# A change to a kernel

A Trainium2 kernel in raw Bass. Each change is traced through the code before it is run; then its result is given, and at the end why.

## The inputs

From the reference program:

~~~python
D_MODEL = 1024
BATCH = 1
SEQ = 256
DEPTH = 2
N_MIXERS = 4
GRID_W = 64
CONV_K = 5
NORM_EPS = 1e-6
GDN_HEADS = 8
GDN_DK = 128
GDN_DV = 128
GDN_CHUNK = 64
GDN_QK = GDN_HEADS * GDN_DK
GDN_V = GDN_HEADS * GDN_DV
GDN_CONV_CH = 2 * GDN_QK + GDN_V
GDN_IN = GDN_CONV_CH + GDN_V + 4 * GDN_HEADS
SSD_INNER = 2 * D_MODEL
SSD_HEADDIM = 64
SSD_HEADS = SSD_INNER // SSD_HEADDIM
SSD_GROUPS = 4
SSD_STATE = 128
SSD_CHUNK = 64
SSD_BC = SSD_GROUPS * SSD_STATE
SSD_CONV_CH = SSD_INNER + 2 * SSD_BC
SSD_IN = SSD_INNER + SSD_CONV_CH + 2 * SSD_HEADS
SWA_HEADS = 16
SWA_KV_HEADS = 4
SWA_HEADDIM = 64
SWA_WINDOW = 128
SWA_IN = (SWA_HEADS + 2 * SWA_KV_HEADS) * SWA_HEADDIM
SWA_OUT = SWA_HEADS * SWA_HEADDIM
ROPE_THETA = 10000.0
NA_HEADS = 16
NA_HEADDIM = 64
NA_ROWS = 8
NA_COLS = 16
NA_WIDTH = NA_HEADS * NA_HEADDIM
NA_IN = 3 * NA_WIDTH
PEER_HEADS = 8
PEER_NKEYS = 128
PEER_EXPERTS = PEER_NKEYS * PEER_NKEYS
PEER_QDIM = 256
PEER_HALF = PEER_QDIM // 2
PEER_TOPK = 16
~~~

The reference program's inputs, by name, type and shape:

~~~text
x: float32 [1, 256, 1024]
norm_mix: float32 [2, 1024]
norm_ffn: float32 [2, 1024]
norm_final: float32 [1024]
gdn_w_in: float32 [1, 1024, 4128]
gdn_conv: float32 [1, 5, 3072]
gdn_a_log: float32 [1, 2, 8]
gdn_dt_bias: float32 [1, 2, 8]
gdn_norm: float32 [1, 128]
gdn_w_out: float32 [1, 1024, 1024]
ssd_w_in: float32 [1, 1024, 5184]
ssd_conv: float32 [1, 5, 3072]
ssd_conv_b: float32 [1, 3072]
ssd_a_log: float32 [1, 2, 32]
ssd_dt_bias: float32 [1, 2, 32]
ssd_d: float32 [1, 32]
ssd_norm: float32 [1, 2048]
ssd_w_out: float32 [1, 2048, 1024]
swa_w_in: float32 [0, 1024, 1536]
swa_sink: float32 [0, 16]
swa_w_out: float32 [0, 1024, 1024]
na_w_in: float32 [0, 1024, 3072]
na_rpb: float32 [0, 16, 15, 31]
na_w_out: float32 [0, 1024, 1024]
peer_w_q: float32 [2, 1024, 2048]
peer_keys: float32 [2, 8, 2, 128, 128]
peer_u: float32 [2, 16384, 1024]
peer_v: float32 [2, 16384, 1024]
~~~

## The kernel

This version passes the check below. Parts that the changes do not touch are left out, as marked.

~~~python
from contextlib import ExitStack
import numpy as np
import concourse.bass as bass
from concourse import mybir
F32 = mybir.dt.float32
F32R = mybir.dt.float32r
U32 = mybir.dt.uint32
ALU = mybir.AluOpType
ACT = mybir.ActivationFunctionType
AX = mybir.AxisListType
P = 128
D = 1024
KD = D // P
T = 256
NT = T // P
# ... lines 16 to 22 left out
SH = 32
SP_ = 64
SG = 4
SR = SH // SG
SI = SH * SP_
SX = SI // P
SC = SX + 2 * SG
# ... lines 30 to 33 left out
RING = 4
SPLIT = 4
# ... lines 36 to 38 left out
    rows = [j == i, j <= i, j >= i, j < i, j > i, np.ones((P, P)), np.broadcast_to(i, (P, P))]
    levels = []
    for flip in (False, True):
        for level in range(LEVELS):
            b = 1 << level
            hi, lo = (j, i) if flip else (i, j)
            levels.append((hi // b % 2 == 1) & (lo // b == hi // b - 1))
    return [np.stack([np.asarray(r, np.float32) for r in m], axis=1) for m in (rows, levels)]
C_EYE, C_UPI, C_LOI, C_UPS, C_LOS, C_ONE, C_IOTA, C_ALL = range(8)
def weight_stream(a):
    order = []
    for hf in range(2):
        order += [(("gz", hf, k), a["gdn_z"][hf, k]) for k in range(KD // 2)]
    order += [(("gq", m), a["gdn_qkv"][m]) for m in range(GC)]
    order += [(("go", k), a["gdn_out"][k]) for k in range(GH)]
    tables = []
    def peer(lyr):
        run = [(("pq", lyr, m), a["peer_wq"][lyr, m]) for m in range(HP)]
# ... lines 57 to 65 stand in the diff
def hybrid_encoder(nc, a, out):
    order, at, tables = weight_stream(a)
    ctx = ExitStack()
    with ctx:
        def sb(name, shape, dt=F32):
            return ctx.enter_context(nc.sbuf_tensor(name, shape, dt))
        def sem(name):
            return ctx.enter_context(nc.semaphore(name))
        PS = [ctx.enter_context(nc.psum_tensor(f"bank{i}", [P, 512], F32)) for i in range(8)]
        def cutter(tensor, size):
            at_column = [0]
            def take(*shape, dt=None):
                n = int(np.prod(shape))
                v = tensor[:, at_column[0]:at_column[0] + n]
                at_column[0] += n
                assert at_column[0] <= size, at_column
                if dt is not None:
                    v = v.bitcast(dt)
# ... lines 84 to 92 left out
        x_sb = sb("x_sb", [P, NT, D])
        hT = [sb("hT_" + s, [P, KD, T], F32R) for s in ("hi", "lo")]
        ring = sb("ring", [P, RING, D])
        w_part = [sb("w_" + s, [P, SPLIT, D // 2], F32R) for s in ("hi", "lo")]
        p_ag = [sb("p_ag_" + s, [P, 2, T], F32R) for s in ("hi", "lo")]
        const = sb("const", [P, C_ALL, P])
        arena = sb("arena", [P, P * T])
        work = sb("work", [P, 2304])
        small = sb("small", [P, 1660])
        h_tok = arena[:, 14336:14336 + NT * D].rearrange("p (t d) -> p t d", t=NT)
        h_junk = arena[:, 18432:18432 + D]
        last_gain = ring[:, 0, :]
# ... lines 105 to 110 left out
        norm_w = tiny(4, KD)
# ... lines 112 to 120 left out
        g_wg = take(KD, 4 * GH)
# ... lines 122 to 145 left out
        s_conv = tiny(SC, TAPS)
        s_cbias = tiny(SC)
        s_wg = work[:, 0:KD * 2 * SH].rearrange("p (k c) -> p k c", k=KD)
        s_bias, s_alog, s_nega, s_D = tiny(2 * SH), tiny(2 * SH), tiny(2 * SH), tiny(SH)
        s_dt, s_da, s_ac, s_nac = (tiny(NT, 2 * SH) for _ in range(4))
        over_g = cutter(g_scratch, 512)
        s_z, s_mx, s_ab = (over_g(NT, 2 * SH) for _ in range(3))
        s_ss, s_ms, s_root, s_inv, s_new, s_rstd = (tiny(NT, SG) for _ in range(6))
        take = cutter(arena, P * T)
        s_feat = take(SC, T)
        s_tok = take(NT, SI)
        s_siluz = take(NT, SI)
        s_y = take(NT, SI)
        s_skip = take(NT, SI)
        s_CB = take(SG, NT, 3, P)
# ... lines 161 to 165 left out
        s_gain = arena[:, 25600:25600 + SI]
# ... lines 167 to 172 left out
        p_hot = flat(p_qT, "h t").rearrange("p (h k) -> p h k", h=NT * PH)
        p_top = take(NT, HP, TOPK)
        p_idx = take(NT, HP, TOPK, dt=U32)
        p_idxf = take(NT, HP, TOPK)
        p_best = take(NT * PH, TOPK)
        p_pos = take(NT * PH, TOPK, dt=U32)
        p_ab = take(2, NT * PH, TOPK, dt=U32)
        p_abf = take(2, NT * PH, TOPK)
        p_key = take(2, NT * PH, TOPK)
        p_gate = take(NT * PH, TOPK)
        p_sum, p_rsum = take(NT * PH), take(NT * PH)
        p_map = arena[:, :].rearrange("p (i t) -> p i t", i=P)
        take = cutter(work, 2304)
        p_T = take(3, T)
        p_A = take(8, P)
        p_B = [flat(v[:, :, :], "s t").rearrange("p (s d) -> p s d", s=4) for v in p_ag]
        p_minus = g_scratch[:, 0:T]
# ... lines 190 to 196 stand in the diff
        landed = [sem(f"unit_landed{i}") for i in range(RING)]
        hi_ready, lo_ready = sem("hi_ready"), sem("lo_ready")
        half_used = sem("half_used")
        dve_chain = sem("dve_chain")
        n_sq, n_mean, n_rooted, n_h, n_hTps, n_hT = (sem("n_" + s) for s in (
            "squares", "mean", "root", "h", "hT_psum", "hT"))
        row_hi, row_lo, picks, n_hTlo, oT_lo, keys_loaded, s_wg_loaded = sem("row_hi"), sem("row_lo"), sem("picks"), sem("n_hT_lo"), sem("oT_lo"), sem("keys_loaded"), sem("s_wg_loaded")
        x_added = sem("x_added")
        oT_psum, oT_ready, o_ready = sem("oT_psum"), sem("oT_ready"), sem("o_ready")
        SEM = {s: sem(s) for s in (
            "g_gate_ps g_zs g_pads g_padded g_conved g_silued g_gateb g_gact g_gexp g_gg g_betas g_cum g_cumsb g_exps "
            "g_tokps g_toksb g_sqsum g_mean g_root g_qk g_backps g_backsb g_bc g_dexp g_logE g_E g_kq g_KE g_A g_P g_mask g_Yps g_Y "
            "g_Zps g_TT g_Tps g_T g_kS g_U0 g_vn0 g_S1ps g_S1 g_RQ g_v1 g_int g_U1 g_vn1 g_Ops g_O g_osum g_omean g_oroot g_gz "
            "s_gate_ps s_gateb s_gexp s_pads s_mv s_yg s_zs s_padded s_conved s_silued s_gact s_sp s_da s_cum s_nac s_tokps s_toksb s_skip "
            "s_cbps s_cb s_cbl s_bc s_d s_e s_off s_m s_yps s_y s_ss s_mean s_root "
            "p_qps p_q p_sps p_s p_top p_ex p_exd p_key p_Tps p_Tsb p_hot p_hotS p_hotB p_dist p_sq p_mapps p_map p_mul p_gelu p_gated p_ag_hi p_ag "
            "finished stored").split()}
# ... lines 214 to 216 left out
        def _(sp):
            sp.dma_start(x_sb[:, :, :], a["x"]).then_inc(x_loaded, 16)
            def load_unit(n):
                if n >= RING:
                    sp.wait_ge(lo_ready, 2 * (n - RING + 1))
                sp.dma_start(ring[:, n % RING, :], order[n][1]).then_inc(landed[n % RING], 16)
            def load_tables(lyr):
                n0 = tables[lyr]
                U, V = a["peer_u"][lyr], a["peer_v"][lyr]
                def one(k, table, i, it=0, tiles=0):
                    sp.wait_ge(lo_ready, it * 8 + 2 * (n0 + k - RING + 1))
                    src = table[bass.ds(it * tiles + i, 1)].rearrange("a p c -> p (a c)") if tiles else table[i]
                    sp.dma_start(ring[:, (n0 + k) % RING, :], src).then_inc(landed[(n0 + k) % RING], 16)
# ... lines 230 to 244 left out
            while n < len(order):
                if order[n] is None:
# ... lines 247 to 251 left out
            sp.wait_ge(half_used, 2 * len(order))
# ... lines 253 to 257 left out
        def _(pe):
            def mm(o, w, r, first=True, last=True):
                return pe.matmul(o, w, r, start=first, stop=last)
            def part_mm(o, w, r, first, last):
                mm(o, w(0), r(0), first, False)
                mm(o, w(0), r(1), False, False)
                return mm(o, w(1), r(0), False, last)
            def half(n, hf, it=0, step=0):
                pe.wait_ge(lo_ready, it * step + (2 * n + hf + 1))
                return (2 * n + hf) % SPLIT
            def turn_h(i):
                pe.wait_ge(n_h, 2 * (i + 1))
                for b in range(4):
                    for kk in range(2):
                        for t in range(NT):
                            k = 2 * b + kk
                            last = pe.transpose(PS[b][:, (2 * kk + t) * P:(2 * kk + t + 1) * P],
                                                h_tok[:, t, k * P:(k + 1) * P], ident)
                    last.then_inc(n_hTps, 1)
            def await_h(fresh, k):
                if fresh is not None:
                    pe.wait_ge(n_hTlo, KD * fresh + k + 1)
            def by_token(name, bank, fresh=None):
                for q in range(KD // 2):
                    for kk in range(2):
                        k = 2 * q + kk
                        s = half(at[(*name, q)], kk)
                        await_h(fresh, k)
                        for t in range(NT):
                            last = part_mm(PS[bank + t][:, :], lambda p: hT[p][:, k, t * P:(t + 1) * P],
                                           lambda p: w_part[p][:, s, :], k == 0, k == KD - 1)
                        last.then_inc(half_used, 1)
            def columns(o, n, it=0, step=0, fresh=None):
                for hf in range(2):
                    s = half(n, hf, it, step)
                    for kk in range(KD // 2):
                        k = KD // 2 * hf + kk
                        await_h(fresh, k)
                        last = part_mm(o, lambda p: w_part[p][:, s, kk * P:(kk + 1) * P],
                                       lambda p: hT[p][:, k, :], k == 0, k == KD - 1)
                    last.then_inc(half_used, 1)
            def rows_of(n, src, first, last_one, it=0, step=0):
                for hf in range(2):
                    s = half(n, hf, it, step)
                    for t in range(NT):
                        last = part_mm(PS[4 + 2 * t + hf][:, :], lambda p: src(p, t),
                                       lambda p: w_part[p][:, s, :], first, last_one)
                    last.then_inc(half_used, 1)
            def by_channel(name, bank, fresh=None):
                columns(PS[bank][:, 0:T], at[name], fresh=fresh)
            def out_row(name, k, tiles):
                rows_of(at[(name, k)], lambda p, t: hT[p][:, k % KD, t * P:(t + 1) * P], k == 0, k == tiles - 1)
            def spread_row(bank, h, heads):
                w = pick[0:heads, h:h + 1].to_broadcast([heads, P])
                mm(bank[:, :], w, row[0][0:heads, :], True, False)
                return mm(bank[:, :], w, row[1][0:heads, :], False, True)
            def gate_logits(o, wg, k, t):
                mm(o, hT[0][:, k, t * P:(t + 1) * P].bitcast(F32), wg[:, k, :], k == 0, False)
                return mm(o, hT[1][:, k, t * P:(t + 1) * P].bitcast(F32), wg[:, k, :], False, k == KD - 1)
            def gdn():
                for hf in range(2):
                    by_token(("gz", hf), 4 + 2 * hf, None if hf else 0)
                pe.wait_ge(small_loaded, 16 * N_SMALL)
                for t in range(NT):
                    for k in range(KD):
# ... lines 323 to 450 left out
                for c in range(NT):
                    for hg in range(2):
                        for e in range(4):
                            o = PS[4 + 2 * c + hg][:, e * P:(e + 1) * P]
                            f, r = system(0, 4 * hg + e, c), system(1, 4 * hg + e, c)
                            mm(o, g_tok[:, c, 4 * hg + e, :], g_vn[:, f, :], True, False)
                            last = mm(o, g_PTb[:, 4 * hg + e, c, :], g_vn[:, r, :], False, True)
                        last.then_inc(SEM["g_Ops"], 1)
                for t in range(NT):
                    pe.wait_ge(o_ready, t + 1)
                    for b in range(4):
                        for kk in range(2):
                            last = pe.transpose(PS[b][:, (2 * kk + t) * P:(2 * kk + t + 1) * P],
                                                g_o[:, t * GH + 2 * b + kk, :], ident)
                        if t == NT - 1:
                            last.then_inc(oT_psum, 1)
                pe.wait_ge(oT_lo, 4)
# ... lines 468 to 477 stand in the diff
                        last = gate_logits(PS[2][:, t * 64:(t + 1) * 64], s_wg, k, t)
# ... lines 479 to 486 stand in the diff
                        for e in range(2):
                            last = pe.transpose(PS[4 + gi % 4][:, (2 * t + e) * P:(2 * t + e + 1) * P],
                                                s_feat[:, 2 * gi + e, t * P:(t + 1) * P], ident)
                    last.then_inc(SEM["s_tokps"], 1)
                for m in range(SC):
                    if m >= 2:
                        pe.wait_ge(SEM["s_padded"], m - 1)
                    by_channel(("sx", m), m % 2)
                    if m >= 3 and m % 2 and (m - 3) // 2 < SX // 2:
                        turn_tok((m - 3) // 2)
                pe.wait_ge(SEM["s_da"], 1)
                f, r = slice(0, SH), slice(SH, 2 * SH)
                mm(PS[3][:, 0:32], upper, s_da[:, 0, f])
                mm(PS[3][:, 64:96], ones, s_da[:, 0, f], True, False)
                mm(PS[3][:, 64:96], upper, s_da[:, 1, f], False, True)
                mm(PS[3][:, 96:128], lower, s_da[:, 1, r])
                mm(PS[3][:, 32:64], ones, s_da[:, 1, r], True, False)
                mm(PS[3][:, 32:64], lower, s_da[:, 0, r], False, True)
                mm(PS[2][0:SH, 0:P], s_da[:, 0, f], upper)
                mm(PS[2][0:SH, P:2 * P], s_da[:, 0, f], ones, True, False)
                mm(PS[2][0:SH, P:2 * P], s_da[:, 1, f], upper, False, True)
                mm(PS[2][0:SH, 2 * P:3 * P], s_da[:, 1, r], ones, True, False)
                mm(PS[2][0:SH, 2 * P:3 * P], s_da[:, 0, r], lower, False, True)
                mm(PS[2][0:SH, 3 * P:4 * P], s_da[:, 1, r], lower).then_inc(SEM["s_cum"], 1)
                pe.wait_ge(SEM["s_silued"], SC)
                pe.wait_ge(SEM["s_toksb"], SX // 2)
                for g in range(SG):
                    if g >= 2:
                        pe.wait_ge(SEM["s_cb"], g - 1)
                    for st in range(NT):
                        last = mm(PS[6 + g % 2][:, st * T:(st + 1) * T], s_feat[:, SX + g, st * P:(st + 1) * P],
                                  s_feat[:, SX + SG + g, :])
                    last.then_inc(SEM["s_cbps"], 1)
                pe.wait_ge(picks, 2)
                pe.wait_ge(row_lo, 2)
                pe.wait_ge(SEM["s_nac"], 1)
                pe.wait_ge(SEM["s_padded"], SC)
                def spread(h):
                    if h >= 2:
                        pe.wait_ge(SEM["s_e"], h - 1)
                    spread_row(PS[h % 2], h, SH).then_inc(SEM["s_bc"], 1)
                def y_head(h):
                    g, b = h // SR, 2 + 2 * (h // SR % 2)
                    if h % SR == 0 and g >= 2:
                        pe.wait_ge(SEM["s_y"], 2 * (g - 1))
                    pe.wait_ge(SEM["s_m"], h + 1)
                    o = slice(h % SR * SP_, (h % SR + 1) * SP_)
                    x0, x1 = (s_tok[:, t, h * SP_:(h + 1) * SP_] for t in range(NT))
                    mm(PS[b][:, o], s_M[:, h % 2, 0, 0, :], x0, True, False)
# ... lines 536 to 543 stand in the diff
                y_head(SH - 1)
                def turn_y(gi):
                    pe.wait_ge(o_ready, 2 + NT * (gi // 2 + 1))
                    if gi >= 4:
                        pe.wait_ge(oT_lo, 4 + gi - 3)
                    for kk in range(2):
                        for t in range(NT):
                            k = 2 * gi + kk
                            last = pe.transpose(PS[gi % 4][:, (2 * kk + t) * P:(2 * kk + t + 1) * P],
                                                s_y[:, t, k * P:(k + 1) * P], ident)
                    last.then_inc(oT_psum, 1)
                for gi in range(4):
                    turn_y(gi)
                for k in range(SX):
                    if k % 2 == 0:
                        pe.wait_ge(oT_lo, 4 + k // 2 + 1)
                    out_row("so", k, SX)
                    if k % 2 and k // 2 + 4 < SX // 2:
# ... lines 562 to 642 left out
        def _(dve):
# ... lines 644 to 663 left out
            def norm(i):
                norm_stats(i)
                for t in range(NT):
                    dve.tensor_scalar(h_tok[:, t, :], x_sb[:, t, :], n_rstd[:, t:t + 1], None, ALU.mult).then_inc(n_h, 1)
                for k in range(KD):
                    if k % 2 == 0:
                        dve.wait_ge(n_hT, KD * i + k + 2)
                    dve.scalar_tensor_tensor(hT[1][:, k, :], PS[k // 2][:, (k % 2) * T:(k % 2 + 1) * T], norm_w[:, i, k:k + 1],
                                             hT[0][:, k, :].bitcast(F32), ALU.mult, ALU.subtract).then_inc(n_hTlo, 1)
            def rest_of_rows(i, heads):
                dve.wait_ge(row_hi, i + 1)
                dve.tensor_tensor(row[1][0:heads, :], PS[2][0:heads, :], row[0][0:heads, :].bitcast(F32),
                                  ALU.subtract).then_inc(row_lo, 1)
            def rest_of_oT(base, gi):
                dve.wait_ge(oT_ready, base + gi + 1)
                b = gi % 4
                dve.tensor_tensor(hT[1][:, 2 * b:2 * b + 2, :], PS[b][:, :].rearrange("p (e t) -> p e t", e=2),
# ... lines 681 to 690 stand in the diff
                    for hf in range(2):
                        v = x_sb[:, t, hf * 512:(hf + 1) * 512]
                        dve.tensor_tensor(v, PS[4 + 2 * t + hf][:, :], v, ALU.add).then_inc(x_added, 1)
            def conv(m, pad, acc, taps, padded, conved, silued):
                dve.wait_ge(padded, m + 1)
                if m >= 4:
                    dve.wait_ge(silued, m - 3)
                o = acc[:, m % 4, :]
                link(dve.tensor_scalar(o, pad[:, m % 4, 0:T], taps[:, m, 0:1], None, ALU.mult))
                for j in range(1, TAPS):
                    ins = dve.scalar_tensor_tensor(o, pad[:, m % 4, j:j + T], taps[:, m, j:j + 1], o, ALU.mult, ALU.add)
                    if j < TAPS - 1:
                        link(ins)
                    else:
                        ins.then_inc(conved, 1)
            def gdn():
                link(dve.memset(flat(g_pad, "s w"), 0.0))
# ... lines 708 to 728 left out
                dve.tensor_tensor(flat(g_gt, "t c"), PS[3][:, 32:64], flat(g_gc, "t c"), ALU.subtract).then_inc(SEM["g_cumsb"], 1)
# ... lines 730 to 743 left out
                def decay(h):
                    dve.wait_ge(SEM["g_bc"], h + 1)
                    tmp = g_tmp[:, 2 * (h % 2):2 * (h % 2) + 2, :]
                    for c in range(NT):
                        lo = slice(c * P, (c + 1) * P)
                        dve.tensor_scalar(g_E[:, h, lo], PS[h % 2][:, lo], g_gc[:, c, h:h + 1], 0.0, ALU.subtract, ALU.min)
                        last = dve.tensor_scalar(tmp[:, c, :], PS[h % 2][:, T + c * P:T + (c + 1) * P],
                                                 g_gc[:, c, GH + h:GH + h + 1], 0.0, ALU.subtract, ALU.min)
# ... lines 752 to 774 left out
                for n in range(LEVELS * GB):
# ... lines 776 to 779 left out
                    if level == 0:
                        dve.wait_ge(SEM["g_Yps"], n + 1)
                        dve.tensor_tensor(Tb, rows(ident, 4), bank(n % 2), ALU.subtract).then_inc(SEM["g_T"], 1)
                        dve.tensor_tensor(TTb, rows(ident, 4), g_mask[:, 4 * (n % 2):4 * (n % 2) + 4, :],
                                          ALU.subtract).then_inc(SEM["g_TT"], 1)
                        continue
                    dve.wait_ge(SEM["g_Zps"], n - GB + 1)
                    dve.tensor_tensor(TTb, TTb, bank(6 + n % 2), ALU.subtract).then_inc(SEM["g_TT"], 1)
# ... lines 788 to 798 left out
                for q4 in range(4):
# ... lines 800 to 804 left out
                    dve.tensor_tensor(vp, g_tok[:, c, 2 * GH + h0:2 * GH + h0 + 4, :], vp, ALU.subtract).then_inc(SEM["g_v1"], 1)
# ... lines 806 to 830 left out
                residual(at[("go", GH - 1)])
            def ssd():
# ... lines 833 to 846 left out
                for m in range(SC):
# ... lines 848 to 853 left out
                rest_of_rows(1, SH)
                for g in range(SG):
# ... lines 856 to 862 left out
                    last.then_inc(SEM["s_cb"], 1)
                dve.wait_ge(SEM["s_cb"], SG)
                def decay(h):
# ... lines 866 to 868 left out
                    for st in range(NT):
                        for d in range(2):
                            last = dve.tensor_scalar(s_E[:, h % 2, st, d, :], PS[h % 2][:, d * T + st * P:d * T + (st + 1) * P],
                                                     s_ac[:, st, d * SH + h:d * SH + h + 1], 0.0, ALU.subtract, ALU.min)
                    last.then_inc(SEM["s_d"], 1)
                def weigh(h):
                    g = h // SR
                    dve.wait_ge(SEM["s_e"], h + 1)
                    if h >= 2:
                        dve.wait_ge(SEM["s_yps"], h - 1)
                    for st in range(NT):
                        for d in range(2):
                            last = dve.scalar_tensor_tensor(
                                s_M[:, h % 2, st, d, :], s_CB[:, g, st, d, :], s_dt[:, st, d * SH + h:d * SH + h + 1],
                                s_E[:, h % 2, st, d, :], ALU.mult, ALU.mult)
                    last.then_inc(SEM["s_mv"], 1)
                def group_out(g):
                    for lt in range(NT):
                        dve.wait_ge(SEM["s_yps"], SR * (g + 1))
                        v = slice(g * 512, (g + 1) * 512)
# ... lines 889 to 905 stand in the diff
                dve.wait_ge(SEM["s_root"], 1)
                polish(s_ms, s_root, s_inv, s_new, s_rstd)
                dve.wait_ge(gain_loaded, 16)
                for g in range(SG):
                    for t in range(NT):
                        v = s_y[:, t, g * 512:(g + 1) * 512]
                        dve.scalar_tensor_tensor(v, v, s_rstd[:, t, g:g + 1], s_gain[:, g * 512:(g + 1) * 512],
                                                 ALU.mult, ALU.mult).then_inc(o_ready, 1)
                for gi in range(SX // 2):
                    rest_of_oT(4, gi)
                residual(at[("so", SX - 1)])
            def top16(rows4):
                def all_four(op):
                    for values, top, idx in rows4:
                        last = op(values, top, idx)
                    return last
                link(all_four(lambda v, top, idx: dve.max(top[:, 0:8], v)))
                all_four(lambda v, top, idx: dve.max_index(idx[:, 0:8], top[:, 0:8], v))
# ... lines 924 to 926 left out
            def route(lyr):
# ... lines 928 to 945 left out
                dve.tensor_tensor(p_gate, p_best, p_best[:, :, 0:1].to_broadcast([P, NT * PH, TOPK]),
                                  ALU.subtract).then_inc(SEM["p_ex"], 1)
# ... lines 948 to 994 left out
            def experts(lyr):
# ... lines 996 to 998 left out
                def parts(i, v, it=0, tiles=0):
                    link_in_loop(dve.tensor_copy(p_ag[0][:, i % 2, :], v), it, tiles, P * lyr + i)
                    dve.tensor_tensor(p_ag[1][:, i % 2, :], v, p_ag[0][:, i % 2, :].bitcast(F32),
                                      ALU.subtract).then_inc(SEM["p_ag"], 1)
# ... lines 1003 to 1005 left out
                def early(i, it=0, tiles=0):
                    if tiles or i >= 2:
                        dve.wait_ge(half_used, it * 8 + 2 * (n1 + i - 1))
# ... lines 1009 to 1020 left out
                dve.wait_ge(lo_ready, 2 * (n1 + 2))
# ... lines 1022 to 1062 left out
        def _(act):
            def copy(o, i, scale=1.0):
                return act.activation(o, i, ACT.Copy, scale=scale)
            def split_half(n, hf, it=0, step=0):
                if n >= len(order):
                    return
                if hf == 0:
                    act.wait_ge(landed[n % RING], it * (step * 16 // (2 * RING)) + 16 * (n // RING + 1))
                if 2 * n + hf >= SPLIT:
                    act.wait_ge(half_used, it * step + (2 * n + hf + 1 - SPLIT))
                copy(w_part[0][:, (2 * n + hf) % SPLIT, :], ring[:, n % RING, hf * 512:(hf + 1) * 512]).then_inc(hi_ready, 1)
            def split(n, it=0, step=0):
                for hf in range(2):
                    split_half(n, hf, it, step)
# ... lines 1077 to 1086 left out
            def norm(i):
# ... lines 1088 to 1090 left out
                if i == 0:
                    split(0)
                    split(1)
                    act.wait_ge(const_loaded, 32)
                for k in range(KD):
                    act.wait_ge(n_hTps, 4 * i + k // 2 + 1)
                    copy(hT[0][:, k, :], PS[k // 2][:, (k % 2) * T:(k % 2 + 1) * T], norm_w[:, i, k:k + 1]).then_inc(n_hT, 1)
            def rows_out(heads):
                copy(row[0][0:heads, :], PS[2][0:heads, :]).then_inc(row_hi, 1)
                copy(pick, const[0:SH, C_EYE, 0:SH]).then_inc(picks, 1)
# ... lines 1101 to 1104 left out
            def gdn():
                for hf in range(2):
                    for q in range(KD // 2):
                        split(at[("gz", hf, q)] + 2)
                    act.wait_ge(half_used, 2 * (at[("gz", hf, 3)] + 1))
                    for t in range(NT):
                        act.activation(g_siluz[:, t, hf * 512:(hf + 1) * 512], PS[4 + 2 * hf + t][:, :], ACT.Silu).then_inc(SEM["g_zs"], 1)
# ... lines 1112 to 1116 left out
                def silu(m):
                    act.wait_ge(SEM["g_conved"], m + 1)
                    act.activation(g_feat[:, m, :], g_acc[:, m % 4, :], ACT.Silu).then_inc(SEM["g_silued"], 1)
                act.wait_ge(SEM["g_pads"], 1)
                for m in range(GC):
                    split_half(at[("gq", m)] + 2, 0)
                    act.wait_ge(half_used, 2 * (at[("gq", m)] + 1))
# ... lines 1124 to 1126 left out
                    split_half(at[("gq", m)] + 2, 1)
# ... lines 1128 to 1160 left out
                    if GB <= n - 3 < (LEVELS - 1) * GB:
                        T_out(n - 3)
                for q4 in range(4):
                    act.wait_ge(SEM["g_S1ps"], q4 + 1)
                    copy(g_S[:, 4 * q4:4 * q4 + 4, :], PS[4 + q4][:, :].rearrange("p (s d) -> p s d", s=4)).then_inc(SEM["g_S1"], 1)
                for t in range(NT):
                    for s in range(t * GH, (t + 1) * GH):
                        if s % 4 == 0:
                            act.wait_ge(SEM["g_O"], s // 4 + 1)
                        last = act.activation(g_sq[:, s, :], g_o[:, s, :], ACT.Square, accum_out=g_ss[:, 0, s:s + 1])
                    last.then_inc(SEM["g_osum"], 1)
                    act.wait_ge(SEM["g_omean"], t + 1)
                    s = slice(t * GH, (t + 1) * GH)
                    act.activation(g_root[:, 0, s], g_ms[:, 0, s], ACT.Sqrt).then_inc(SEM["g_oroot"], 1)
                for b in range(4):
                    act.wait_ge(oT_psum, b + 1)
                    copy(hT[0][:, 2 * b:2 * b + 2, :], PS[b][:, :].rearrange("p (e t) -> p e t", e=2)).then_inc(oT_ready, 1)
# ... lines 1178 to 1189 stand in the diff
                def silu(m):
                    act.wait_ge(SEM["s_conved"], m + 1)
                    act.activation(s_feat[:, m, :], s_acc[:, m % 4, :], ACT.Silu, bias=s_cbias[:, m:m + 1]).then_inc(SEM["s_silued"], 1)
                act.wait_ge(SEM["s_pads"], 1)
                for m in range(SC):
                    split_half(at[("sx", m)] + 2, 0)
                    act.wait_ge(half_used, 2 * (at[("sx", m)] + 1))
                    if m >= 4:
                        act.wait_ge(SEM["s_conved"], m - 3)
                    copy(s_pad[:, m % 4, 2:2 + T], PS[m % 2][:, 0:T]).then_inc(SEM["s_padded"], 1)
                    split_half(at[("sx", m)] + 2, 1)
                    if m:
                        silu(m - 1)
                silu(SC - 1)
                act.wait_ge(SEM["s_cum"], 1)
# ... lines 1205 to 1210 stand in the diff
                        act.activation(s_junk, s_y[:, t, g * 512:(g + 1) * 512], ACT.Square,
                                       accum_out=s_ss[:, t, g:g + 1]).then_inc(SEM["s_ss"], 1)
                        act.wait_ge(SEM["s_ss"], 2 * g + t + 1)
                for h in range(SH):
                    act.wait_ge(SEM["s_bc"], h + 1)
                    if h >= 2:
                        act.wait_ge(SEM["s_m"], h - 1)
                    act.wait_ge(SEM["s_d"], h + 1)
                    act.activation(s_E[:, h % 2, 0, 2, :], PS[h % 2][:, P:2 * P], ACT.Exp, bias=s_nac[:, 0, h:h + 1])
                    act.activation(s_E[:, h % 2, 1, 2, :], PS[h % 2][:, T:T + P], ACT.Exp, bias=s_nac[:, 1, SH + h:SH + h + 1])
                    v = s_E[:, h % 2, :, 0:2, :].rearrange("p t e d -> p t (e d)")
# ... lines 1222 to 1229 stand in the diff
                act.activation(s_root, s_ms, ACT.Sqrt).then_inc(SEM["s_root"], 1)
                def y_out(gi):
                    act.wait_ge(oT_psum, 4 + gi + 1)
                    b = gi % 4
                    copy(hT[0][:, 2 * b:2 * b + 2, :], PS[b][:, :].rearrange("p (e t) -> p e t", e=2)).then_inc(oT_ready, 1)
                for gi in range(4):
                    y_out(gi)
                for k in range(SX):
                    split(at[("so", k)] + 2)
                    if k % 2 and k // 2 + 4 < SX // 2:
                        y_out(k // 2 + 4)
            def route(lyr):
                for m in range(HP):
                    split_half(at[("pq", lyr, m)] + 2, 0)
                    act.wait_ge(half_used, 2 * (at[("pq", lyr, m)] + 1))
                    copy(p_qT[:, m, :], PS[4 + m % 2][:, 0:T]).then_inc(SEM["p_q"], 1)
                    split_half(at[("pq", lyr, m)] + 2, 1)
# ... lines 1247 to 1250 left out
            def experts(lyr):
# ... lines 1252 to 1254 left out
                def early(i, it=0, tiles=0):
                    split_half(n0 + i + 2, 0, it, 8)
                    act.wait_ge(half_used, it * 8 + 2 * (n0 + i + 1))
                    o = flat(p_map[:, bass.ds(it * tiles + i, 1), :], "i t") if tiles else p_map[:, i, :]
                    act.activation(o, PS[i % 2][:, 0:T], ACT.Gelu).then_inc(SEM["p_gelu"], 1)
                    split_half(n0 + i + 2, 1, it, 8)
                def late(i, n, it=0, tiles=0):
                    split_half(n + 2, 0, it, 8)
                    act.wait_ge(half_used, it * 8 + 2 * (n + 1))
# ... lines 1264 to 1266 left out
                    split_half(n + 2, 1, it, 8)
# ... lines 1268 to 1296 left out
                with act.Fori(0, EARLY // 4) as it:
                    for i in range(4):
                        split(n1 + i + 2, it, 8)
                late(i0, n2)
                late(i0 + 1, n2 + 1)
                split(n2 + 4)
                with act.Fori(0, (P - EARLY) // 2 - 2) as it:
                    for e in range(2):
                        late(i0 + 2 + e, n2 + 3 + 2 * e, it, 2)
                        split(n2 + 6 + 2 * e, it, 8)
                late(P - 2, n3 - 5)
                split(n3 - 2)
                late(P - 1, n3 - 3)
                split(n3)
                split(n3 + 1)
# ... lines 1312 to 1325 left out
        def _(pool):
# ... lines 1327 to 1339 left out
            def rest_of_unit(n, it=0, step=0):
                for hf in range(2):
                    pool.wait_ge(hi_ready, it * step + (2 * n + hf + 1))
                    s = (2 * n + hf) % SPLIT
                    pool.tensor_tensor(w_part[1][:, s, :], ring[:, n % RING, hf * 512:(hf + 1) * 512],
                                       w_part[0][:, s, :].bitcast(F32), ALU.subtract).then_inc(lo_ready, 1)
            def rest_of_units(first, end):
                for n in range(first, end):
                    rest_of_unit(n)
            def early_experts(lyr, start):
                rest_of_units(start, tables[lyr] + 2)
# ... lines 1351 to 1353 left out
                def squares(it, q, first):
# ... lines 1355 to 1358 left out
                    pool.tensor_tensor(v, rows(iota, 2), key, ALU.subtract).then_inc(SEM["p_dist"], 1)
# ... lines 1360 to 1370 left out
            rest_of_units(0, at[("go", 2)])
# ... lines 1372 to 1380 left out
                if n >= 2:
                    pool.wait_ge(SEM["g_Yps"], n - 1)
                    if n - 2 < GB:
                        pool.wait_ge(SEM["g_TT"], n - 2 + 1)
                d = b // (GB // 2)
                pool.tensor_tensor(g_mask[:, 4 * (n % 2):4 * (n % 2) + 4, :], g_AT[:, 4 * b:4 * b + 4, :],
                                   rows(levels[:, d * LEVELS + level, :], 4), ALU.mult).then_inc(SEM["g_mask"], 1)
            pool.wait_ge(SEM["g_U0"], 1)
            for q4 in range(4):
                d, h0 = q4 // 2, 4 * (q4 % 2)
                pool.tensor_tensor(g_kS[:, 4 * q4:4 * q4 + 4, :], g_tok[:, d, GH + h0:GH + h0 + 4, :],
                                   wide(g_wx[:, d, d * GH + h0:d * GH + h0 + 4], P), ALU.mult).then_inc(SEM["g_kS"], 1)
            QE = g_E.rearrange("p h (c i) -> p h c i", c=NT)
            for c in range(NT):
                pool.tensor_tensor(g_tok[:, c, 0:GH, :], QE[:, :, c, :], rows(upper, GH), ALU.mult).then_inc(SEM["g_P"], 1)
                pool.tensor_tensor(g_PTb[:, :, c, :], QE[:, :, c, :], rows(lower, GH), ALU.mult).then_inc(SEM["g_P"], 1)
            rest_of_units(at[("go", 2)], at[("pq", 0, 0)])
            load_keys(0)
# ... lines 1399 to 1409 stand in the diff
                    pool.wait_ge(SEM["s_yps"], h - 1)
                off = s_M[:, h % 2, :, 2, :]
                pool.tensor_tensor(off, s_CB[:, h // SR, :, 2, :], s_E[:, h % 2, :, 2, :], ALU.mult).then_inc(SEM["s_off"], 1)
                pool.wait_ge(SEM["s_off"], h + 1)
                dt = flat(s_dt, "t c")[:, h:h + 3 * SH + 1:3 * SH]
                pool.tensor_tensor(off, off, wide(dt, P), ALU.mult)
                pool.wait_ge(SEM["s_mv"], h + 1)
                m = s_M[:, h % 2]
                pool.tensor_tensor(m[:, :, 0, :], m[:, :, 0, :], m[:, :, 1, :], ALU.add).then_inc(SEM["s_m"], 1)
# ... lines 1419 to 1427 stand in the diff
def layout(i):
    c = np.ascontiguousarray
    def by_token(w):
        n = w.shape[1] // 512
        return c(w.reshape(KD // 2, 2, P, n, 512).transpose(3, 0, 2, 1, 4).reshape(n, KD // 2, P, D))
    def by_channel(w):
        n = w.shape[1] // P
        return c(w.reshape(KD, P, n, P).transpose(2, 1, 0, 3).reshape(n, P, D))
    def gates(w):
        return c(w.reshape(KD, P, -1).transpose(1, 0, 2))
    def taps(w):
        return c(w.reshape(TAPS, -1, P).transpose(2, 1, 0))
    masks, levels = host_constants()
    g, s = i["gdn_w_in"][0], i["ssd_w_in"][0]
    qkv, ch = GC * P, SC * P
    return {
        "x": c(i["x"][0].reshape(NT, P, D).transpose(1, 0, 2)),
        "const": masks, "levels": levels.astype(np.float16),
        "norms": c(np.stack([i["norm_mix"][0], i["norm_ffn"][0], i["norm_mix"][1], i["norm_ffn"][1]])
                   .reshape(4, KD, P).transpose(2, 0, 1)),
        "norm_final": i["norm_final"],
        "gdn_qkv": by_channel(g[:, :qkv]), "gdn_z": by_token(g[:, qkv:qkv + D]), "gdn_gates": gates(g[:, qkv + D:]),
# ... lines 1450 to 1452 left out
        "ssd_z": by_token(s[:, :SI]), "ssd_xbc": by_channel(s[:, SI:SI + ch]), "ssd_gates": gates(s[:, SI + ch:]),
        "ssd_conv": taps(i["ssd_conv"][0]), "ssd_conv_b": c(i["ssd_conv_b"][0].reshape(SC, P).T),
# ... lines 1455 to 1458 left out
        "peer_u": c(i["peer_u"].reshape(2, P, P, KD, P).transpose(0, 1, 4, 3, 2).reshape(2, P, P, D)),
# ... lines 1460 to 1473 left out
~~~

## The check

Each version is built for the chip and then run in the instruction-level simulator with its race detector on. The run must end, and the outputs must be finite and agree with the reference within bounds. A version can fail by a data race, a semaphore race, a deadlock, NaN or inf, wrong values, a read of memory that it has not written, or a refusal by the build. The simulator fills memory that was never written with NaN and refuses most reads of bytes that still belong to an earlier tile. The race detector takes semaphore waits and drains, with what follows from them, as order. Queue order serves between TensorE's matmuls and transposes, except in the row-tile case below; on another engine it does not order a compute instruction's write after an earlier compute instruction's read, whatever the distance. It also counts as data races, when nothing orders them, two engines on one PSUM bank and 32-partition quadrant, reads included; two matmuls from different row tiles of one tiling mode into one bank and quadrant; and two Pool instructions in which different Q7 cores both read or both write the same 16 partitions, the cores being counted from each operand's start partition. A wait on an engine's compute instruction covers its earlier compute instructions. Most reads of SBUF or PSUM bytes last written under another tensor's name are refused, padding included.

## Change 1, to the kernel above

~~~diff
--- before.py
+++ after.py
@@ -57,9 +57,9 @@
         tables.append(len(order) + len(run))
         return run + [None] * (2 * P)
     order += peer(0)
-    for nb in range(SI // 512):
+    order += [(("sx", m), a["ssd_xbc"][m]) for m in range(SC)]
+    for nb in range(SG):
         order += [(("sz", nb, k), a["ssd_z"][nb, k]) for k in range(KD // 2)]
-    order += [(("sx", m), a["ssd_xbc"][m]) for m in range(SC)]
     order += [(("so", k), a["ssd_out"][k]) for k in range(SX)]
     order += peer(1)
     return order, {o[0]: n for n, o in enumerate(order) if o is not None}, tables
@@ -190,7 +190,7 @@
         p_sq = take(4, P)
         p_act = work[:, 0:2 * T].rearrange("p (s t) -> p s t", s=2)
         row = [flat(p[0:SH, :, :], "s t") for p in p_ag]
-        pick = hT[0][0:SH, 0, 0:SH]
+        pick = sb("pick", [SH, SH], F32R)[:, :]
         x_loaded, small_loaded, gain_loaded = sem("x_loaded"), sem("small_loaded"), sem("gain_loaded")
         const_loaded = sem("const_loaded")
         last_gain_loaded = sem("last_gain_loaded")
@@ -468,10 +468,7 @@
                 for k in range(GH):
                     out_row("go", k, GH)
             def ssd():
-                for nb in range(SI // 512):
-                    if nb >= 2:
-                        pe.wait_ge(SEM["s_zs"], 2 * (nb - 1))
-                    by_token(("sz", nb), 4 + 2 * (nb % 2), None if nb else 2)
+                await_h(2, KD - 1)
                 pe.wait_ge(s_wg_loaded, 16)
                 for t in range(NT):
                     for k in range(KD):
@@ -479,8 +476,6 @@
                 last.then_inc(SEM["s_gate_ps"], 1)
                 def turn_tok(gi):
                     pe.wait_ge(SEM["s_silued"], 2 * gi + 2)
-                    if gi == 0:
-                        pe.wait_ge(SEM["s_zs"], 8)
                     if gi >= 4:
                         pe.wait_ge(SEM["s_toksb"], gi - 3)
                     for t in range(NT):
@@ -536,8 +531,19 @@
                     mm(PS[b][:, o], s_M[:, h % 2, 1, 2, :], x1, False, True)
                     mm(PS[b + 1][:, o], s_M[:, h % 2, 0, 2, :], x0, True, False)
                     mm(PS[b + 1][:, o], s_M[:, h % 2, 1, 0, :], x1, False, True).then_inc(SEM["s_yps"], 1)
+                def gate_half(h):
+                    nb, q, kk = h // SR, h // 2 % (KD // 2), h % 2
+                    k = 2 * q + kk
+                    if k == 0:
+                        pe.wait_ge(SEM["s_zs" if nb else "s_cb"], 2 * nb if nb else SG)
+                    s = half(at[("sz", nb, q)], kk)
+                    for t in range(NT):
+                        last = part_mm(PS[6 + t][:, :], lambda p: hT[p][:, k, t * P:(t + 1) * P],
+                                       lambda p: w_part[p][:, s, :], k == 0, k == KD - 1)
+                    last.then_inc(half_used, 1)
                 for h in range(SH):
                     spread(h)
+                    gate_half(h)
                     if h >= 2:
                         y_head(h - 2)
                 y_head(SH - 2)
@@ -681,10 +687,12 @@
                                   hT[0][:, 2 * b:2 * b + 2, :].bitcast(F32), ALU.subtract).then_inc(oT_lo, 1)
             def rest_of_unit(n, it=0, step=0):
                 for hf in range(2):
-                    dve.wait_ge(hi_ready, it * step + (2 * n + hf + 1))
-                    s = (2 * n + hf) % SPLIT
-                    dve.tensor_tensor(w_part[1][:, s, :], ring[:, n % RING, hf * 512:(hf + 1) * 512],
-                                      w_part[0][:, s, :].bitcast(F32), ALU.subtract).then_inc(lo_ready, 1)
+                    rest_of_half(n, hf, it, step)
+            def rest_of_half(n, hf, it=0, step=0):
+                dve.wait_ge(hi_ready, it * step + (2 * n + hf + 1))
+                s = (2 * n + hf) % SPLIT
+                dve.tensor_tensor(w_part[1][:, s, :], ring[:, n % RING, hf * 512:(hf + 1) * 512],
+                                  w_part[0][:, s, :].bitcast(F32), ALU.subtract).then_inc(lo_ready, 1)
             def residual(last_unit):
                 dve.wait_ge(half_used, 2 * (last_unit + 1))
                 for t in range(NT):
@@ -889,17 +897,23 @@
                         if lt == 0:
                             dve.wait_ge(SEM["s_skip"], SR * (g + 1))
                         dve.tensor_tensor(s_y[:, lt, v], PS[2 + 2 * (g % 2) + lt][:, :], s_skip[:, lt, v], ALU.add).then_inc(SEM["s_y"], 1)
+                def gate_rest(h):
+                    rest_of_half(at[("sz", 0, 0)] + h // 2 + 2, h % 2)
+                dve.wait_ge(lo_ready, 2 * at[("sz", 0, 2)])
                 for h in range(SH):
                     decay(h)
                     if h:
+                        gate_rest(h - 1)
                         weigh(h - 1)
                     if h > SR and h % SR == 3:
                         group_out(h // SR - 1)
                 weigh(SH - 1)
+                gate_rest(SH - 1)
                 group_out(SG - 1)
                 for t in range(NT):
                     v = s_y[:, t, (SG - 1) * 512:]
                     dve.wait_ge(SEM["s_y"], NT * (SG - 1) + t + 1)
+                    dve.wait_ge(SEM["s_zs"], NT * (SG - 1) + t + 1)
                     dve.tensor_tensor(v, v, s_siluz[:, t, (SG - 1) * 512:], ALU.mult).then_inc(SEM["s_yg"], 1)
                 dve.wait_ge(SEM["s_ss"], NT * SG)
                 dve.tensor_scalar(s_ms, s_ss, 1.0 / 512, EPS, ALU.mult, ALU.add).then_inc(SEM["s_mean"], 1)
@@ -1178,12 +1192,6 @@
                 for k in range(GH):
                     split(at[("go", k)] + 2)
             def ssd():
-                for nb in range(SI // 512):
-                    for q in range(KD // 2):
-                        split(at[("sz", nb, q)] + 2)
-                    act.wait_ge(half_used, 2 * (at[("sz", nb, 3)] + 1))
-                    for t in range(NT):
-                        act.activation(s_siluz[:, t, nb * 512:(nb + 1) * 512], PS[4 + 2 * (nb % 2) + t][:, :], ACT.Silu).then_inc(SEM["s_zs"], 1)
                 act.activation(s_nega, s_alog, ACT.Exp)
                 act.wait_ge(SEM["s_gateb"], 1)
                 softplus_tail(s_ab, SEM["s_gexp"], 1).then_inc(SEM["s_gact"], 1)
@@ -1205,6 +1213,10 @@
                 rows_out(SH)
                 act.wait_ge(SEM["s_nac"], 1)
                 act.wait_ge(SEM["s_toksb"], SX // 2)
+                def group_gate(g):
+                    act.wait_ge(half_used, 2 * (at[("sz", g, 3)] + 1))
+                    for t in range(NT):
+                        act.activation(s_siluz[:, t, g * 512:(g + 1) * 512], PS[6 + t][:, :], ACT.Silu).then_inc(SEM["s_zs"], 1)
                 def group_squares(g):
                     for t in range(NT):
                         act.wait_ge(SEM["s_yg"], 2 * g + t + 1)
@@ -1222,8 +1234,12 @@
                     act.activation(v, v, ACT.Exp).then_inc(SEM["s_e"], 1)
                     o = slice(h * SP_, (h + 1) * SP_)
                     copy(s_skip[:, :, o], s_tok[:, :, o], s_D[:, h:h + 1]).then_inc(SEM["s_skip"], 1)
+                    if h and h % SR == 0:
+                        group_gate(h // SR - 1)
+                    split_half(at[("sz", 0, 0)] + h // 2 + 2, h % 2)
                     if h > SR and h % SR == 5:
                         group_squares(h // SR - 1)
+                group_gate(SG - 1)
                 act.activation(n_idle, n_root, ACT.Sqrt)
                 group_squares(SG - 1)
                 act.wait_ge(SEM["s_mean"], 1)
@@ -1399,11 +1415,10 @@
             early_experts(0, at[("pq", 0, 0)])
             pool.wait_ge(x_added, 8)
             pool.dma_start(s_wg, a["ssd_gates"]).then_inc(s_wg_loaded, 16)
-            pool.wait_ge(lo_ready, 2 * at[("sz", 0, 0)])
-            rest_of_units(at[("sz", 0, 0)], at[("so", 2)])
+            pool.wait_ge(lo_ready, 2 * at[("sx", 0)])
+            rest_of_units(at[("sx", 0)], at[("sz", 0, 2)])
             pool.wait_ge(SEM["s_silued"], SC)
             pool.dma_start(s_gain, a["ssd_norm"].partition_broadcast(P)).then_inc(gain_loaded, 16)
-            pool.wait_ge(SEM["s_zs"], 8)
             for h in range(SH):
                 pool.wait_ge(SEM["s_e"], h + 1)
                 if h >= 2:
@@ -1419,9 +1434,11 @@
                 if h > SR and h % SR == 4:
                     g = h // SR - 1
                     for t in range(NT):
+                        pool.wait_ge(SEM["s_zs"], 2 * g + t + 1)
                         pool.wait_ge(SEM["s_y"], 2 * g + t + 1)
                         v = s_y[:, t, g * 512:(g + 1) * 512]
                         pool.tensor_tensor(v, v, s_siluz[:, t, g * 512:(g + 1) * 512], ALU.mult).then_inc(SEM["s_yg"], 1)
+            pool.wait_ge(lo_ready, 2 * at[("so", 2)])
             rest_of_units(at[("so", 2)], at[("pq", 1, 0)])
             load_keys(1)
             early_experts(1, at[("pq", 1, 0)])
~~~

### Trace

**Step 1. Hunks in order.**
- `weight_stream`: the 24 `sx` units now precede the 16 `sz` units; `so` follows.
- `pick`: leaves `hT[0]` for a new [32, 32] F32R tensor.
- PE `ssd`: the `sz` block goes, `await_h(2, KD - 1)` comes.
- `turn_tok`: the `s_zs` 8 wait goes.
- PE head loop: `gate_half(h)` into banks 6 and 7.
- DVE: `rest_of_half` split out.
- DVE head loop: `gate_rest`, a `lo_ready` wait, an `s_zs` wait before the last product.
- ACT: the `sz` block goes; `group_gate` and `split_half` enter the head loop.
- Pool: `rest_of_units` ends at `("sz",0,2)`, per-tile `s_zs` waits, and a wait for `2 * at[("so", 2)]`.

**Step 2. Space.** Bytes per partition: x_sb 8192, hT 16384, ring 16384, w_part 16384, p_ag 4096, const 4096, arena 131072, work 9216, small 6640. The sum is 212464. `pick` adds 128, giving 212592. The Trainium skill's SBUF page leaves about 208 KiB. The visible tensors fit with 400 to spare. Further allocations in left-out lines cannot be counted.

**Step 3. Who writes `pick`?** `rows_out` writes it on ACT: `copy(pick, const[0:SH, C_EYE, 0:SH]).then_inc(picks, 1)`. In SSD, `pe.wait_ge(picks, 2)` precedes the spreads. The GDN call writes the same name; its reader lines are left out. Dtype and the 32-partition start at 0 are as before. The move matters because `gate_half` reads all of `hT` during the heads, where the old `pick` would have destroyed a corner.

**Step 4. Does anything else write `hT` too early?** `y_out` writes `hT[0]` after `act.wait_ge(oT_psum, 4 + gi + 1)`. PE raises that in `turn_y`, behind `gate_half(31)`, and matmuls complete in program order. `rest_of_oT` follows `oT_ready`. `hT` survives the loop.

**Step 5. Start of PE `ssd`.** `await_h(2, 7)` waits for `n_hTlo >= 24`, which is the last lo part of norm 2. DVE waited on `n_hT` for each pair, so ACT has also finished banks 0 to 3. Gate logits in bank 2 and `sx` in banks 0 and 1 are therefore free. Banks 4 to 7 for `turn_tok(0)` were last read by `residual`; DVE's norm followed it, and `turn_h` waited on `n_h`. With no `sz` reader of those banks left, the removed `s_zs` wait had nothing more to guard.

**Step 6. Unit hand-over.** Let Z = at("sz",0,0).
- ACT: the table loops end by splitting the next two units, now sx0 and sx1. The `sx` loop splits sx m+2; m = 22 and 23 give Z and Z+1. The heads give Z + h//2 + 2, from Z+2 at h = 0 to Z+17 = so1 at h = 31. The `so` loop starts at so2. No gap or repeat.
- Rest: Pool covers up to Z+1. DVE waits `lo_ready >= 2(Z+2)` and does halves Z+2 to Z+17. Pool waits `2 * at[("so", 2)]` = 2(Z+18), then does so2 onward. Each change of incrementer is fenced by the full earlier count, so no wait can be met by mixed increments.
- PE: `gate_half(h)` uses unit Z + h//2, half h%2. h = 0 is Z; h = 13 has nb 1, q 2, kk 1, unit Z+6; h = 31 is Z+15. All in stream order, as `half_used` requires.

**Step 7. Slots.** The split at h has half index 2Z+4+h and waits `half_used >= 2Z+h+1`, which means `gate_half(h)` has finished. That PE read followed its `lo_ready`, so the old `w_part` readers are done. DVE writes lo only after `hi_ready`. SP reloads the ring slot after `lo_ready >= 2(n-3)`; for unit Z+2+h//2 that needs `gate_rest` only through h-7, well behind.

**Step 8. Banks 6 and 7.** The CB matmuls also use them. `gate_half(0)` waits `s_cb` 4, incremented by DVE after each group. The gates of nb = 1 wait `s_zs >= 2`, nb = 3 waits 6, so ACT has read the previous group. `y_head` uses 2 to 5, `spread` 0 and 1. The accumulation starts at h%8 = 0 and stops at 7 with no other write in those banks. Afterwards `out_row` writes 6 and 7; it follows `o_ready`, which follows `s_root`, behind `group_gate(3)` on ACT. No bank is shared unordered.

**Step 9. Can the loop lock up?** At h = 0, PE spreads, then gates with Pool's halves; DVE decays; ACT does exp, then splits after gate 0. DVE iteration 1: decay(1), `gate_rest(0)`, `weigh(0)`. Gate 4 needs `gate_rest(0)`, whose split needed only gate 0.

At h = 8, PE gate 8 waits `s_zs` 2. ACT 8 needs `s_bc` 9, issued before the gate; `s_m` 7, from Pool 6 and weigh(6) in DVE 7, which needs `gate_rest(6)` and `s_yps` 5 from `y_head(4)` at PE 6; and `s_d` 9. Then `group_gate(0)` needs gates 0 to 7. All are earlier. The split of h = 8 comes after `group_gate(0)`, so gate 8 can run first.

At h = 12, Pool waits `s_zs` 1, 2 (ACT 8) and `s_y` 1, 2 (DVE 11, needing `y_head(7)` at PE 9). ACT 13 splits before `group_squares(0)`, and Pool 12 needs weigh(12) in DVE 13, whose `gate_rest(12)` was split at ACT 12. The chain runs on. h = 16 and 24 repeat the h = 8 shape.

At the end, `gate_rest(31)` needs ACT split 31 and gate 31, which needs `gate_rest(27)`. ACT issues `group_gate(3)` before `group_squares(3)`, so DVE's `s_zs` 7 and 8 arrive.

**Step 10. `s_siluz`.** It occupies arena columns 10240 to 14336, apart from s_feat, s_tok, s_y and s_skip. Pool reads g = 0, 1, 2 after `2 * g + t + 1`; DVE reads g = 3 after 6 + t + 1. Both match ACT's two increments per group. Weight block nb spans columns nb·512, the same as group g, so values agree. Earlier users of those columns in the layer-0 table work precede norm 2.

**Step 11. Before the heads.** DVE's wait on `2 * at[("sz", 0, 2)]` depends on Pool's work ahead of its `s_silued` wait, and on ACT splits inside the `sx` loop. No cycle. Pool's start count `2 * at[("sx", 0)]` equals the old position, the first unit after layer 0. The left-out DVE lines could still mention `s_zs`, but no printed line shows this.

**Step 12. Weighing.** No printed line yields a fault. The riskiest new access is PE's write to banks 6 and 7 across ACT's Silu reads, closed by `pe.wait_ge(SEM["s_zs" if nb else "s_cb"], 2 * nb if nb else SG)`. Remaining doubt lies in the narrow SBUF margin and unseen lines. The expected result is a pass.

Verdict before the run: it passes the check (chance of passing: 86 in 100).

### Result

The version passed the check.

## Why change 1 passed

A near version deadlocked:

~~~text
DeadlockException: Deadlock detected!
simulate(): machine quiescent with 12 timeline(s) still parked — deadlock:
  Core 0: ACT waits for PE, PE waits for ACT.
  The program has branches, so an instruction said to be still to come may never run.
  Core 0: ACT is stuck at I-11679 (Activation, kernel.py:1079): half_used (Sem111) is 680 and must be >= 681. PE I-4925 (Matmult, kernel.py:260) would add 1, but comes 6 instructions after I-4919, where PE is stuck; 135 more instructions would add to it.
[cut]
~~~

From that version to this one:

~~~diff
--- before.py
+++ after.py
@@ -1235,7 +1235,7 @@
                     o = slice(h * SP_, (h + 1) * SP_)
                     copy(s_skip[:, :, o], s_tok[:, :, o], s_D[:, h:h + 1]).then_inc(SEM["s_skip"], 1)
-                    split_half(at[("sz", 0, 0)] + h // 2 + 2, h % 2)
                     if h and h % SR == 0:
                         group_gate(h // SR - 1)
+                    split_half(at[("sz", 0, 0)] + h // 2 + 2, h % 2)
                     if h > SR and h % SR == 5:
                         group_squares(h // SR - 1)
~~~

The weak point is the group boundary. For `h = 8`, `gate_half(8)` starts a new sum in banks 6 and 7, so PE first waits for `s_zs` 2, which `group_gate(0)` on ACT raises. In the same ACT trip, `split_half(at[("sz", 0, 0)] + h // 2 + 2, h % 2)` has half index 2Z + 12, where Z is the first `sz` unit, and waits for `half_used` 2Z + 9, the increment of `gate_half(8)`. The passing code calls `group_gate(h // SR - 1)` before that split. `group_gate(0)` needs only gates 0 to 7, so `s_zs` reaches 2 and PE goes on.

The near version puts the split first. ACT then waits for gate 8 while gate 8 waits for a Silu that stands behind the split. With Z = 336, 2Z + 9 is 681, the count in the message: `half_used (Sem111) is 680 and must be >= 681`. The awaited increment is PE I-4925, 6 instructions after I-4919. The message names no semaphore for PE; `s_zs` is the likely one. The rule, from the code: an engine must not wait for work that needs an increment it issues only later. The order inside one ACT trip decides it.

On a chip. No chip run of this version is shown, and a pass in the simulator leaves that open.

The trace in hindsight. Step 9 decided it: "The split of h = 8 comes after `group_gate(0)`, so gate 8 can run first", which is the order the near version reverses. Step 2 is false in "const 4096": `C_ALL` is 7, so `const` takes 7 × 128 × 4 = 3584 bytes. "The sum is 212464" should be 211952, "giving 212592" should be 212080, and "with 400 to spare" should be about 750, over the visible tensors. The pass settles the doubt about further allocations and about left-out lines that might still wait on `s_zs`; both had rested on unseen lines.

To carry over. When a loop on one engine both frees a PSUM bank for the next group and waits for a unit which that next group must consume, put the freeing reads first, and check the first trip of each group with real semaphore counts.
